# A change to a kernel

A Trainium2 kernel in Tile. Each change is traced through the code before it is run; then its result is given, and at the end why.

## The reference

~~~python
import jax, jax.numpy as jnp
from jax import lax
import numpy as np
D_MODEL = 1024
BATCH = 1
SEQ = 1024
DEPTH = 1
CHUNK = 64
Q_BLOCK = 128
SB_HEADS = 8
SB_HEAD_DIM = 64
SB_WIDTH = SB_HEADS * SB_HEAD_DIM
HG_HEADS = 4
HG_HEAD_DIM = 128
HG_WIDTH = HG_HEADS * HG_HEAD_DIM
N_BRANCH = 2
D_FF = 4 * D_MODEL
IN_COLS = 3 * SB_WIDTH + 4 * HG_WIDTH + N_BRANCH * D_MODEL
EPS = 1e-6
kernel_name = "hybrid_stickbreak_hgrn2_gated_merge"
def rmsnorm(x, g):
    xf = x.astype(jnp.float32)
    y = xf * lax.rsqrt(jnp.mean(xf * xf, axis=-1, keepdims=True) + EPS)
    return y * g.astype(jnp.float32)
def split_heads(t, n_heads):
    b, s, w = t.shape
    return t.reshape(b, s, n_heads, w // n_heads).transpose(0, 2, 1, 3)
def merge_heads(t):
    b, h, s, d = t.shape
    return t.transpose(0, 2, 1, 3).reshape(b, s, h * d)
def stick_breaking_attention(q, k, v):
    b, h, s, dh = q.shape
    nb = s // Q_BLOCK
    scale = dh ** -0.5
    qb = q.reshape(b, h, nb, Q_BLOCK, dh).transpose(2, 0, 1, 3, 4)
    kpos = jnp.arange(s)
    def block(args):
        qi, i = args
        qpos = i * Q_BLOCK + jnp.arange(Q_BLOCK)
        z = jnp.einsum('bhqd,bhkd->bhqk', qi, k) * scale
        mask = kpos[None, :] < qpos[:, None]
        log_beta = jax.nn.log_sigmoid(z)
        log_rem = jnp.where(mask, log_beta - z, 0.0)
        between = lax.cumsum(log_rem, axis=3, reverse=True) - log_rem
        w = jnp.where(mask, jnp.exp(log_beta + between), 0.0)
        return jnp.einsum('bhqk,bhkd->bhqd', w, v)
    out = lax.map(block, (qb, jnp.arange(nb)))
    return out.transpose(1, 2, 0, 3, 4).reshape(b, h, s, dh)
def hgrn2_chunkwise(q, k, v, log_f):
    b, h, s, dk = q.shape
    dv = v.shape[-1]
    nc = s // CHUNK
    def to_chunks(t):
        return t.reshape(b, h, nc, CHUNK, t.shape[-1]).transpose(2, 0, 1, 3, 4)
    qc, kc, vc, gc = to_chunks(q), to_chunks(k), to_chunks(v), to_chunks(log_f)
    causal = jnp.arange(CHUNK)[:, None] >= jnp.arange(CHUNK)[None, :]
    def step(state, inp):
        qi, ki, vi, gi = inp
        bcum = jnp.cumsum(gi, axis=2)
        diff = bcum[:, :, :, None, :] - bcum[:, :, None, :, :]
        decay = jnp.exp(jnp.where(causal[:, :, None], diff, -jnp.inf))
        scores = jnp.einsum('bhtd,bhsd,bhtsd->bhts', qi, ki, decay)
        o = jnp.einsum('bhts,bhse->bhte', scores, vi) \
            + jnp.einsum('bhtd,bhde->bhte', qi * jnp.exp(bcum), state)
        b_last = bcum[:, :, -1:, :]
        k_dec = ki * jnp.exp(b_last - bcum)
        state = jnp.exp(b_last[:, :, 0, :])[..., None] * state \
            + jnp.einsum('bhsd,bhse->bhde', k_dec, vi)
        return state, o
    s0 = jnp.zeros((b, h, dk, dv), jnp.float32)
    _, o = lax.scan(step, s0, (qc, kc, vc, gc))
    return o.transpose(1, 2, 0, 3, 4).reshape(b, h, s, dv)
def hybrid_layer(x, layer, norm1_g, w_in, b_gate, lb_logits, hg_norm_g, w_o_sb, w_o_hg, w_out,
                 norm2_g, w_ff1, w_ff2):
    f32 = jnp.float32
    xn = rmsnorm(x, norm1_g[layer])
    u = xn @ w_in[layer].astype(f32)
    c = np.cumsum([SB_WIDTH, SB_WIDTH, SB_WIDTH, HG_WIDTH, HG_WIDTH, HG_WIDTH, HG_WIDTH, D_MODEL])
    q_sb, k_sb, v_sb, f_raw, i_hg, q_hg, g_hg, gate_sb, gate_hg = jnp.split(u, list(c), axis=-1)
    o_sb = stick_breaking_attention(split_heads(q_sb, SB_HEADS), split_heads(k_sb, SB_HEADS),
                                    split_heads(v_sb, SB_HEADS))
    o_sb = merge_heads(o_sb)
    lb_all = jnp.cumsum(jax.nn.softmax(lb_logits.astype(f32), axis=0), axis=0)
    lb = lb_all[layer]
    sig = jax.nn.sigmoid(f_raw)
    f = lb + (1.0 - lb) * sig
    log_f = jnp.log(f)
    k_hg = (1.0 - lb) * jax.nn.sigmoid(-f_raw)
    o_hg = hgrn2_chunkwise(split_heads(jax.nn.silu(q_hg), HG_HEADS), split_heads(k_hg, HG_HEADS),
                           split_heads(i_hg, HG_HEADS), split_heads(log_f, HG_HEADS))
    o_hg = rmsnorm(o_hg, hg_norm_g[layer].reshape(HG_HEADS, 1, HG_HEAD_DIM))
    o_hg = merge_heads(o_hg) * jax.nn.silu(g_hg)
    bg = b_gate[layer].astype(f32)
    g_a = jax.nn.sigmoid(gate_sb + bg[:D_MODEL])
    g_b = jax.nn.sigmoid(gate_hg + bg[D_MODEL:])
    merged = g_a * (o_sb @ w_o_sb[layer].astype(f32)) + g_b * (o_hg @ w_o_hg[layer].astype(f32))
    h = x.astype(f32) + merged @ w_out[layer].astype(f32)
    hn = rmsnorm(h, norm2_g[layer])
    a = jnp.square(jax.nn.relu(hn @ w_ff1[layer].astype(f32)))
    h = h + a @ w_ff2[layer].astype(f32)
    return h
def setup_inputs(seed: int = 0) -> dict:
    key = jax.random.key(seed)
    ks = jax.random.split(key, 14)
    f32 = jnp.float32
    def nrm(k, shape, fan_in):
        return jax.random.normal(k, shape, f32) * (fan_in ** -0.5)
    return {
        "x": jax.random.normal(ks[0], (BATCH, SEQ, D_MODEL), f32),
        "norm1_g": 1.0 + 0.05 * jax.random.normal(ks[1], (DEPTH, D_MODEL), f32),
        "w_in": nrm(ks[2], (DEPTH, D_MODEL, IN_COLS), D_MODEL),
        "b_gate": 0.05 * jax.random.normal(ks[3], (DEPTH, N_BRANCH * D_MODEL), f32),
        "lb_logits": 0.5 * jax.random.normal(ks[4], (DEPTH + 1, HG_WIDTH), f32),
        "hg_norm_g": 1.0 + 0.05 * jax.random.normal(ks[5], (DEPTH, HG_WIDTH), f32),
        "w_o_sb": nrm(ks[6], (DEPTH, SB_WIDTH, D_MODEL), SB_WIDTH),
        "w_o_hg": nrm(ks[7], (DEPTH, HG_WIDTH, D_MODEL), HG_WIDTH),
        "w_out": nrm(ks[8], (DEPTH, D_MODEL, D_MODEL), D_MODEL),
        "norm2_g": 1.0 + 0.05 * jax.random.normal(ks[9], (DEPTH, D_MODEL), f32),
        "w_ff1": nrm(ks[10], (DEPTH, D_MODEL, D_FF), D_MODEL),
        "w_ff2": nrm(ks[11], (DEPTH, D_FF, D_MODEL), D_FF),
        "final_g": 1.0 + 0.05 * jax.random.normal(ks[12], (D_MODEL,), f32),
    }
def reference(x, norm1_g, w_in, b_gate, lb_logits, hg_norm_g, w_o_sb, w_o_hg, w_out,
              norm2_g, w_ff1, w_ff2, final_g):
    h = x.astype(jnp.float32)
    for layer in range(DEPTH):
        h = hybrid_layer(h, layer, norm1_g, w_in, b_gate, lb_logits, hg_norm_g, w_o_sb, w_o_hg,
                         w_out, norm2_g, w_ff1, w_ff2)
    return rmsnorm(h, final_g).astype(x.dtype)
_drawn_inputs = setup_inputs
def setup_inputs(seed=0):
    import zlib
    import numpy as np
    out = dict(_drawn_inputs(seed))
    spreads = {}
    factors = {'b_gate': 6.422, 'lb_logits': 2.921, 'hg_norm_g': 3.533}
    for name, (base, spread) in spreads.items():
        noise = np.random.default_rng([zlib.crc32(name.encode()), seed]).standard_normal(out[name].shape)
        drawn = base * np.exp(spread * noise) if base else spread * noise
        out[name] = __import__('jax').numpy.asarray(drawn.astype(out[name].dtype))
    for name, factor in factors.items():
        out[name] = (out[name] * factor).astype(out[name].dtype)
    return out
~~~

## The kernel

This version passes the check below. Parts that the changes do not touch are left out, as marked.

~~~python
from collections import deque
from contextlib import ExitStack
import concourse.bass as bass
import concourse.tile as tile
from concourse import mybir
from concourse._compat import with_exitstack
from concourse.masks import make_identity
F32 = mybir.dt.float32
F32R = mybir.dt.float32r
I32 = mybir.dt.int32
U8 = mybir.dt.uint8
AF = mybir.ActivationFunctionType
# ... lines 13 to 17 left out
T = 1024
D = 1024
NT = T // P
# ... lines 21 to 30 left out
C_F, C_I, C_QH, C_GH = 1536, 2048, 2560, 3072
C_GA, C_GB = 3584, 4608
# ... lines 33 to 50 left out
):
# ... lines 52 to 54 left out
    W_IN, W_OSB, W_OHG, W_OUT = w_in[0], w_o_sb[0], w_o_hg[0], w_out[0]
# ... lines 56 to 79 left out
    def after(ins, earlier):
        if earlier is not None and earlier.ins is not ins.ins:
            tc.add_manual_dep(ins.ins, earlier.ins.name, NOSYNC, reason="issue order")
        return ins
    def open_block(name):
# ... lines 85 to 87 left out
        if name == "main":
            lane.ends.append(lane.last)
# ... lines 90 to 92 left out
    def pe(ins):
        lane = lanes[cur[0]]
        for g in lane.gates:
            after(ins, g)
        lane.last = ins
        return ins
# ... lines 99 to 103 left out
    def load(dst, src):
        last_load[0] = after(nc.sync.dma_start(dst, src), last_load[0])
    last_lo, attended, silu = [None], [None], [None]
    turns = {"on": False, "act": None, "dve": None}
    def in_turn(engine, ins):
        if turns["on"]:
            after(ins, turns[engine])
            turns[engine] = ins
        return ins
    hi_behind = [None]
    def hi_copy(dst, src):
        after(in_turn("act", nc.scalar.copy(dst, src)), hi_behind[0])
    def lo_sub(dst, src, hi):
        return in_turn(
# ... lines 118 to 120 left out
    def hi_lo(h, l, src):
        hi_copy(h, src)
        return lo_sub(l, src, h)
# ... lines 124 to 131 left out
        for _ in range(n):
            matmul(warm[:, 0:P], ident, ident, start=True, stop=True)
    keep_warm(10)
    expo = cpool.tile([P, NT], F32, tag="expo", name="expo")
    nc.gpsimd.memset(expo, -0.5)
    xt = []
    def load_x(tb):
        xt.append(slot(f"x{tb}"))
# ... lines 140 to 157 left out
    def turn_vectors(i, j):
        c0, n = (sum(n for _, n in v) for v in (vectors[:i], vectors[i:j]))
# ... lines 160 to 162 left out
        in_turn("dve", nc.vector.tensor_copy(prm[:, c0 : c0 + n], pt[:, :n]))
# ... lines 164 to 198 left out
    last_evac = [None]
    def token_rstd(src, name, scr):
        ssq = small.tile([P, 1], F32, tag="ssq1", name=f"{name}_ss", bufs=4)
        in_turn(
            "act", after(nc.scalar.activation(scr, src, AF.Square, accum_out=ssq), last_evac[0])
# ... lines 204 to 223 left out
    def norm_transpose(acts, half, b0, n, between=None):
# ... lines 225 to 238 left out
        for kt in range(KT):
# ... lines 240 to 246 left out
            in_turn("act", nc.scalar.activation(hi[:, cs], pb, AF.Identity, scale=g))
            in_turn(
# ... lines 249 to 258 left out
    class Quads:
# ... lines 260 to 264 left out
        def fill(self, q, b0, src, name):
            for kp in range(KT // 2):
# ... lines 267 to 277 left out
                last_evac[0] = after(
                    nc.scalar.copy(
                        self.part(self.raw[q, kp], b0, 2), pb.rearrange("p (k t) -> p k t", k=2)
                    ),
                    last_evac[0],
                )
                if q == 0:
                    self.split(1 + kp // 2, kp % 2, self.raw[q, kp], b0, 2)
        def split(self, i, kp, src, pr=0, n=4):
            if (i, kp) not in self.hl:
                self.hl[i, kp] = tuple(slot(f"sq{n_}{i}{kp}", F32R) for n_ in "hl")
            h, l = (self.part(t, pr, n) for t in self.hl[i, kp])
            self.last_lo = hi_lo(h, l, self.part(src, pr, n))
        def sums(self, pr, n, first=True, then=True):
            r = self.raw
            def tt(out, a, b, op):
                after(
# ... lines 295 to 302 left out
            for kp in range(2):
                if pr == 0 and first:
                    self.s1.append(slot(f"sq1{kp}"))
                if first:
# ... lines 307 to 312 left out
        def sum_form(self, i):
# ... lines 314 to 321 left out
            for kp in range(2):
                self.split(i, kp, src[kp])
        def form(self, i, k, c0=0, n=512):
            h, l = self.hl[i, k // 2]
            c = (k % 2) * 512 + c0
            return h[:, c : c + n], l[:, c : c + n]
    class Unit:
        late = False
# ... lines 330 to 338 left out
        def load(self, upto=None):
            self.raw = self.raw or []
            for i, dmas in list(enumerate(self.pieces))[len(self.raw) : upto]:
# ... lines 342 to 344 left out
                    r = wpool.tile([P, 1024], F32, tag="raw", name=f"{self.name}r{i}")
# ... lines 346 to 349 left out
                self.raw.append(r)
        def split(self, upto=None):
            self.load(upto)
            self.hl = self.hl or []
            for i, r in list(enumerate(self.raw))[len(self.hl) : upto]:
                if self.wide:
                    h = slot(f"{self.name}h{i}", F32R)
                    l = slot(f"{self.name}l{i}", F32R)
                else:
                    h = wpool.tile([P, 1024], F32R, tag="whi", name=f"{self.name}h{i}")
                    l = wpool.tile([P, 1024], F32R, tag="wlo", name=f"{self.name}l{i}")
                lo = after(after(hi_lo(h, l, r), last_lo[0]), attended[0])
                if self.name == "wf1":
                    after(lo, silu[0])
                self.hl.append((h, l))
    def cols_unit(name, parts):
        dmas, c = [], 0
        for mat, c0, n in parts:
            dmas.append((c, n, mat[:, c0 : c0 + n].rearrange("(k p) c -> p k c", p=P)))
            c += n
        return Unit(name, [dmas])
    class Stream:
# ... lines 372 to 376 left out
        def add(self, units, body):
            self.jobs.append((units, body))
            return len(self.jobs)
        def _start(self):
            units, body = self.jobs[self.pos]
            for u in units:
                u.split()
            if (self.pos > 0 or self.eager) and not units[-1].late:
                self.prefetch()
            self.gen = body()
        def prefetch(self):
            nxt = []
            for us, _ in self.jobs[self.pos + 1 :]:
                nxt += [u for u in us if u.hl is None]
                if len(nxt) >= 2:
                    break
            if nxt:
                nxt[0].split()
                nxt[0].split_t()
            if len(nxt) > 1:
                nxt[1].load()
# ... lines 398 to 415 left out
    st = Stream()
    def three(ps, wh, wl, xh, xl, first, last, goes_on=False):
        matmul(ps, wh, xh, start=first, stop=False, skip_group_check=goes_on)
        matmul(ps, wh, xl, start=False, stop=False, skip_group_check=goes_on)
        matmul(ps, wl, xh, start=False, stop=last, skip_group_check=goes_on)
    def proj_half(ps, hl, mov, nk, half, wcol=lambda k: k * P, ts=slice(0, 512)):
        wh, wl = hl
        for kt in range(nk):
# ... lines 424 to 426 left out
            if kt % 2 == 1:
                yield
    def proj_jobs(group, acts):
        def body():
            for half in range(2):
                for name, unit, ep in group:
                    ps = bank(f"{name}_{half}")
                    yield from proj_half(ps, unit.hl[0], acts.mov, KT, half)
                    ep(ps, half)
        return st.add([u for _, u, _ in group], body)
    def token_steps(name, unit, acts, tbs, epilogue, lo_last=False):
        for tb in tbs:
            ps = bank(f"{name}_{tb}")[:, 0:256]
            for lo in (False, True) if lo_last else (None,):
                for kt in range(KT):
                    sh, sl = acts.stat(kt, tb)
                    wh, wl = unit.hl[kt // 4]
                    cs = slice((kt % 4) * 256, (kt % 4 + 1) * 256)
                    if lo is None:
                        three(ps, sh, sl, wh[:, cs], wl[:, cs], kt == 0, kt == KT - 1)
                        if kt == 3:
                            yield
                    elif lo:
                        matmul(ps, sh, wl[:, cs], start=False, stop=kt == KT - 1)
                    else:
                        matmul(ps, sh, wh[:, cs], start=kt == 0, stop=False)
                        matmul(ps, sl, wh[:, cs], start=False, stop=False)
                if lo is False:
                    yield
            epilogue(ps, tb)
            yield
    def wide_unit(name, mat, c0):
        return Unit(
            name,
            [
                [
                    (
                        0,
                        256,
                        mat[k * 512 : (k + 1) * 512, c0 : c0 + 256].rearrange(
# ... lines 467 to 474 left out
    xn = Acts("xn")
    def norm1(tbs):
        for tb in tbs:
            t = xt[tb]
            r = token_rstd(t, f"n1_{tb}", slot(f"n1scr{tb}"))
            in_turn(
# ... lines 481 to 484 left out
    def v_epilogue(quad):
        def ep(ps, tb):
# ... lines 487 to 490 left out
            hi_lo(V[:, tb % 2, :, 0, :], V[:, tb % 2, :, 1, :], src)
        return ep
# ... lines 493 to 495 left out
    def qk_epilogue(h):
        def ep(ps, half):
# ... lines 498 to 507 left out
        return ep
    def v_unit(quad):
        return wide_unit(f"wv{quad}", W_IN, C_V + quad * 256)
    def v_job(quad):
        unit = v_unit(quad)
        return st.add(
            [unit], lambda: token_steps(f"pjv{quad}", unit, xn, range(NT), v_epilogue(quad))
# ... lines 515 to 518 left out
    def first_job():
        name, u_qk, ep = qk_item(0)
        u_v = v_unit(0)
        def body():
            v_ep = v_epilogue(0)
            for half, parts in enumerate((((0, 2), (2, 2)), ((0, 4),))):
                ps = bank(f"{name}_{half}")
                for b0, n in parts:
                    ts = slice(b0 * P, (b0 + n) * P)
                    yield from proj_half(ps[:, ts], u_qk.hl[0], xn.mov, KT, half, ts=ts)
                    if b0 + n == 4:
                        ep(ps, half)
                    if half == 0 and b0 > 0:
                        st.prefetch()
                    tb = 4 * half + b0
                    yield from token_steps("pjv0", u_v, xn, range(tb, tb + n), v_ep, tb == 0)
        return st.add([u_qk], body), u_qk, u_v
    j_first, u_qk0, u_v0 = first_job()
    j_qk = {0: j_first}
    for h in range(1, NHS):
        j_qk[h] = proj_jobs([qk_item(h)], xn)
# ... lines 540 to 544 left out
    lastsel, turn_lo = [None], [None]
    def scores(h, qb):
# ... lines 547 to 551 left out
        for s0 in range(0, nk, step):
# ... lines 553 to 555 left out
            for i, Q in enumerate((QH, QL)):
# ... lines 557 to 563 left out
            c0, e = int(s0 == 0), m - (s0 + m == nk)
            nc.scalar.activation(
                rm[:, s0 + c0 - 1 : s0 + m - 1], z[:, c0:m], AF.Sigmoid, scale=-0.125
            )
            nc.scalar.activation(bt[:, s0 : s0 + e], z[:, :e], AF.Sigmoid, scale=0.125)
# ... lines 569 to 573 left out
    def weights(h, qb):
        nk = (qb + 1) * P
        bt, rm = zs[h, qb]
        cut = qb == NT - 1
        parts = ((512, nk - 1), (0, 512)) if cut else ((0, nk - 1),)
        for i, (a, b) in enumerate(parts):
# ... lines 580 to 588 left out
            if i == 1 or (qb == 5 and h in (2,)):
                after(sc, turn_lo[0])
            m = mul(bt[:, a:b], bt[:, a:b], rm[:, a:b])
            if qb == 5:
                after(m, turn_lo[0])
    def turn(h, qb, between):
# ... lines 595 to 610 left out
        if par == 0:
            for t in tiles[-1]:
                after(nc.gpsimd.memset(t[:, (nkb - 1) % 4, qs].bitcast(F32), 0.0), lastsel[0])
        order = list(enumerate(tiles))
        for i, (th, tl) in order[::-1] if qb == NT - 1 else order:
# ... lines 616 to 618 left out
            if qb == NT - 1 and i == 0:
# ... lines 620 to 625 left out
            turn_lo[0] = hi_lo(
# ... lines 627 to 630 left out
    def values(h, qc):
# ... lines 632 to 649 left out
        nc.scalar.copy(tmp[r : r + DHS, :], po[other : other + DHS, :])
# ... lines 651 to 662 left out
    def f_epilogue(h):
        def ep(ps, half):
            pp, k = hg_slot(h, "pp", half), hg_slot(h, "k", half)
            nc.scalar.activation(k, ps, AF.Sigmoid, scale=-1.0)
# ... lines 667 to 671 left out
                out=pp,
                in0=pp,
                scalar1=oml[:, h : h + 1],
                scalar2=lb[:, h : h + 1],
                op0=ALU.mult,
                op1=ALU.add,
            )
        return ep
    def i_job(h):
        unit = wide_unit(f"wi{h}", W_IN, C_I + h * P)
        def ep(ps, tb):
            for j in range(2):
# ... lines 684 to 690 stand in the diff
            nc.scalar.activation(t, ps, AF.Sigmoid)
            silu[0] = mul(t, ps, t)
        return ep
    j_hg = {}
    def hg_jobs(h):
        for key, c0, ep in (
            ("f", C_F, f_epilogue(h)),
            ("q", C_QH, silu_epilogue(h, "q")),
            ("g", C_GH, silu_epilogue(h, "g")),
        ):
            if key == "g" and h % 2 == 0:
                i_job(h)
            u = cols_unit(f"w{key}{h}", [(W_IN, c0 + h * P, P)])
            j_hg[h] = proj_jobs([(f"pj{key}{h}", u, ep)], xn)
# ... lines 705 to 708 left out
    def make_masks():
# ... lines 710 to 716 left out
        def add_mask(l, m_if):
# ... lines 718 to 724 left out
            masks.append(m)
# ... lines 726 to 735 left out
    def hg_levels(h):
        dec, k, q = (hg[h, n] for n in ("pp", "k", "q"))
        sc = hg[h, "sc"] = slot(f"sc{h}")
        def scores_of(name):
            open_block("main")
            banks = []
            for half in range(2):
                S = bank(f"{name}_{half}")
                for c in range(4):
                    cs = slice((4 * half + c) * P, (4 * half + c + 1) * P)
                    matmul(S[:, c * P : (c + 1) * P], k[:, cs], q[:, cs], start=True, stop=True)
                banks.append(S)
            return banks
        def pairs_of(name, n, *products):
# ... lines 750 to 756 stand in the diff
            open_block("main")
            banks = []
            for c0 in range(0, n, 512):
                S = bank(f"{name}_{c0}")
                matmul(S, ones, h_[:, c0 : c0 + 512], start=True, stop=False)
                matmul(S, ones, l_[:, c0 : c0 + 512], start=False, stop=True)
                banks.append(S)
            return banks
        def blocks_of(t, H):
            return t.rearrange("p (n two h) -> p n two h", two=2, h=H)
        def lay(mask, S, H):
            right = sc.rearrange("p (c n two h) -> p c n two h", c=NT, two=2, h=H)[:, :, :, 1]
            m = blocks_of(mask, H)[:, :, 1].unsqueeze(1).to_broadcast([P, NT, P // (2 * H), H])
            nc.vector.copy_predicated(
                right, m, S.rearrange("p (c n h) -> p c n h", c=NT, h=H)
            )
        pairs = pairs_of(f"sd{h}", T, (k, q, 0))
        for _, cs in halves():
            mul(q[:, cs], q[:, cs], dec[:, cs])
        yield
        for l in range(7):
            H = 1 << l
# ... lines 779 to 795 left out
            else:
                open_block("main")
                S = bank(f"sl{h}_{l}")
                for i, s0 in enumerate(c * P + b for c in range(NT) for b in blocks):
# ... lines 800 to 806 left out
            for half_, cs in halves():
                kv, qv, dv = (blocks_of(t[:, cs], H) for t in (k, q, dec))
                left, right = (dv[:, :, i, H - 1 : H] for i in range(2))
                mul(kv[:, :, 0, :], kv[:, :, 0, :], right.to_broadcast([P, n, H]))
                mul(qv[:, :, 1, :], qv[:, :, 1, :], left.to_broadcast([P, n, H]))
                hg_level[0] = mul(right, right, left)
# ... lines 813 to 817 left out
            elif l == 2:
                for m, S in zip(masks[-2:], sums):
# ... lines 820 to 827 left out
            else:
                for i, b in enumerate(blocks):
                    src = S[0:H].rearrange("p (c b t) -> p c b t", c=NT, t=H)[:, :, i, :]
                    nc.scalar.copy(chunks(sc)[b : b + H, :, b + H : b + 2 * H], src)
            yield
    def hg_tail(h):
        dec, k, q, g, v, sc = (hg.pop((h, n)) for n in ("pp", "k", "q", "g", "v", "sc"))
        fc = small.tile([P, NT], F32, tag="fc", name=f"fc{h}")
# ... lines 836 to 838 left out
        for half in range(2):
# ... lines 840 to 844 left out
            nc.scalar.copy(ktk[:, half * 512 : half * 512 + n * P], pk[:, : n * P])
        yield
# ... lines 847 to 868 left out
        yield
        ons = []
        for half in range(2):
# ... lines 872 to 874 left out
            on = slot_n(f"hon{h}_{half}", 512)
# ... lines 876 to 881 left out
            for j in range(4):
                js = slice(j * P, (j + 1) * P)
                nc.scalar.activation(on[:, js], po[:, js], AF.Square, accum_out=ssq[:, j : j + 1])
            rstd = inv_rms(ssq, 4, 1.0 / P, f"hn{h}_{half}")
            mul(chunks(on), chunks(po), rstd.unsqueeze(2).to_broadcast([P, 4, P]))
            ons.append(on)
            yield
        for half, cs in halves():
# ... lines 890 to 902 left out
            yield
        ohg[h] = g
    class Split:
# ... lines 906 to 908 left out
        def put(self, i, src, behind=None):
            h, l = slot(f"{self.name}h{i}", F32R), slot(f"{self.name}l{i}", F32R)
            after(hi_lo(h, l, src), behind)
# ... lines 912 to 925 left out
    def add(out, a, b):
        return nc.vector.tensor_tensor(out=out, in0=a, in1=b, op=ALU.add)
# ... lines 928 to 937 left out
    def out_weight_sums():
# ... lines 939 to 941 left out
        for op, ways in ((ALU.bypass, plain), (ALU.add, summed)):
            for i, src in ways:
                for r in range(4):
                    rs = slice(r * P, (r + 1) * P)
                    after(nc.gpsimd.dma_start(tw[i][rs], src[rs], accum_op=op), lastsel[0])
                    yield
    def gate_bias(which, cb):
        return prm[:, BG + which * KT + cb : BG + which * KT + cb + 1]
    def gate_cols(which, cb):
        c0 = (C_GA, C_GB)[which] + cb * P
        return slice(c0, c0 + P)
    class RawUnit(Unit):
        late = True
# ... lines 955 to 960 left out
        def split(self):
            if self.hl is not None:
                return
            self.load()
            ra, rb = self.raw
            h, l = (
                wpool.tile([P, 1024], F32R, tag=t, name=f"{self.name}{t}") for t in ("whi", "wlo")
            )
            hi_lo(h, l, ra)
            sub(rb, ra, rb)
            sub(rb[:, 512:], rb[:, 512:], rb[:, 0:512])
            self.hl = [(h, l)]
        def split_t(self):
            if len(self.hl) == 1:
                t = slot(f"{self.name}t", F32R)
                self.hl.append((t[:, 0:512], t[:, 512:]))
                hi_lo(*self.hl[1], self.raw[1][:, 512:])
    raw_units = [RawUnit(cb) for cb in range(KT)]
    def raw_job(cb):
        u = raw_units[cb]
        def steps_of(ps, wt, w0, half_, k0, start):
            wh, wl = u.hl[wt]
            for k in range(4):
                c = (w0 + k) * P
                xh, xl = xn.mov(k0 + k, half_)
# ... lines 986 to 988 left out
                if k % 2 == 1:
                    yield
        def body():
            p1, p14, g1 = (half(f"{n}_{cb}") for n in ("p1", "p14", "g1"))
            ps, p4 = bank(f"pga{cb}"), bank(f"pgq{cb}")
            if cb >= 6:
                load_g1(cb - 6)
            yield from steps_of(ps, 0, 0, 0, 0, True)
            hi_behind[0] = nc.scalar.copy(p1, ps)
            nc.scalar.dma_start(pd[cb][:, 0, :], p1)
            if cb == 0:
                u.split_t()
            st.prefetch()
            hi_behind[0] = None
            yield from steps_of(p4, 1, 0, 1, 4, True)
            add(p14, p1, p4)
            if cb == 3 or cb == KT - 1:
                whole_input(1, int(cb == KT - 1))
            nc.gpsimd.dma_start(pd[cb][:, 1, :], p14)
            yield from steps_of(ps, 0, 4, 0, 4, False)
            nc.scalar.activation(g1, ps, AF.Sigmoid, bias=gate_bias(0, cb))
            nc.scalar.dma_start(gd[cb], g1)
            if cb >= 4:
                a_sb.put(cb - 4, osb[cb - 4])
        return st.add([u], body)
# ... lines 1014 to 1019 left out
    def whole_input(i, j):
        for kp in range(2):
            h, l = (t.bitcast(F32) for t in xn.t[i, 2 * j + kp])
            nc.gpsimd.dma_start(l, h, accum_op=ALU.add)
            whole[i, j, kp] = l
    def sum_forms():
        raw = whole
        def split(m, kp, src):
            forms[m, kp] = tuple(slot(f"gs{n}{m}{kp}", F32R) for n in "hl")
            hi_lo(*forms[m, kp], src)
        for j in range(2):
            whole_input(0, j)
        yield from range(WAIT)
        s1, s2 = {}, {}
        for kp in range(2):
            s1[kp], s2[kp] = slot(f"gs1{kp}"), slot(f"gs2{kp}")
            ins = add(s1[kp], raw[1, 0, kp], raw[1, 1, kp])
            if kp == 0:
                after(ins, hg_sum[0])
            yield
            sub(s2[kp], s1[kp], raw[0, 0, kp])
            yield
            split(6, kp, s2[kp])
            yield
        for kp in range(2):
            split(5, kp, s1[kp])
            yield
        for kp in range(2):
            s3 = slot(f"gs3{kp}")
            sub(s3, raw[0, 0, kp], raw[1, 0, kp])
            yield
            split(7, kp, s3)
            yield
        gp[0].load()
        gp[0].load_sums()
        for kp in range(2):
            s4 = slot(f"gs4{kp}")
            sub(s4, raw[0, 1, kp], s2[kp])
            yield
            split(3, kp, s4)
            yield
        yield from range(4)
        gp[0].split()
    def sb_job(cp):
        src = W_OSB[:, cp * 256 : (cp + 1) * 256].rearrange("(k p) c -> p k c", p=P)
        unit = Unit(f"wo0{cp}", [[(0, 256, src)]])
        def body():
            if cp == 0:
                side.append(sum_forms())
            for j in range(2):
                cb = 2 * cp + j
                if 1 < cb + 1 < KT:
                    load_g1(cb + 1)
                g1 = g1r[cb]
                for i, cs in halves():
                    ps = bank(f"pys{cb}_{i}")
                    for _ in proj_half(
                        ps, unit.hl[0], a_sb.mov, 4, i, lambda k: k * 256 + j * P
                    ):
                        next(side[0], None)
                        yield
                    if i == 0:
                        mul(g1, ps, g1)
                        nc.gpsimd.dma_start(yd[cb][:, i, :], g1)
                    else:
                        y = half(f"ys{cb}")
                        nc.scalar.copy(y, ps)
                        nc.scalar.dma_start(yd[cb][:, i, :], y)
        return st.add([unit], body)
    j_raw = []
    hg_jobs(1)
    j_raw.append(raw_job(0))
    hg_jobs(2)
    j_raw.append(raw_job(1))
    j_raw.append(raw_job(2))
# ... lines 1095 to 1097 left out
    class GatePair:
# ... lines 1099 to 1103 left out
                wpool.tile([P, 1024], F32, tag="raw", name=f"wg{cb}r{i}") for i in range(2)
# ... lines 1105 to 1122 left out
        def split(self, behind=None):
            cb = self.cb
            r0, r1 = self.raw
            s0, s1 = slice(0, 512), slice(512, 1024)
            sub(r0[:, s0], r0[:, s1], r0[:, s0])
            sub(r1[:, s0], r1[:, s1], r0[:, s0])
            h, l = (
                wpool.tile([P, 1024], F32R, tag=t, name=f"{t}g{cb}") for t in ("whi", "wlo")
            )
            after(hi_lo(h, l, r1), behind)
            self.w = {6: (h[:, s0], l[:, s0]), 3: (h[:, s1], l[:, s1])}
            sub(r0[:, s1], r1[:, s1], r0[:, s1])
            h, l = (slot(f"tg{n}{cb}", F32R) for n in "hl")
            after(hi_lo(h, l, r0), behind)
            self.w.update({5: (h[:, s0], l[:, s0]), 7: (h[:, s1], l[:, s1])})
            h, l = (half(f"wo{n}{cb}", F32R) for n in "hl")
            hi_lo(h, l, self.wo)
            self.hg = h, l
        def product(self, i, ps, start):
            open_block("fill")
            wh, wl = self.w[i]
            for k in range(4):
                c = k % 2 * 512
                xh, xl = (t[:, c : c + 512] for t in forms[i, k // 2])
                ws = slice(k * P, (k + 1) * P)
                three(ps, wh[:, ws], wl[:, ws], xh, xl, start and k == 0, k == 3, True)
# ... lines 1149 to 1152 left out
                pass
            return ps
        def gate(self, t, which):
            nc.scalar.activation(t, t, AF.Sigmoid, bias=gate_bias(which, self.cb))
        def x6(self):
            self.X = bank(f"gX{self.cb}")
            self.product(6, self.X, True)
            self.u2 = half(f"gu{self.cb}")
            self.u2_sum = add(self.u2, self.p[:, 0:512], self.X)
        def y5(self):
            self.Y = bank(f"gY{self.cb}")
            self.product(5, self.Y, True)
# ... lines 1165 to 1172 stand in the diff
        def late_half(self):
            ps = self.hg_product(1)
            p1, p14, y = self.p[:, 0:512], self.p[:, 512:1024], self.y[:, 512:1024]
            mul(y, y, p14)
            mul(p1, p1, ps)
            add(y, y, p1)
            self.out(1, y)
        def y3(self):
            self.product(3, self.Y, False)
            add(self.u2, self.u2, self.Y)
            self.gate(self.u2, 1)
        def early_half(self):
# ... lines 1185 to 1189 left out
        def out(self, i, y):
            kp, j = self.cb // 2, self.cb % 2
            if i == 0:
                if (0, kp) not in mgs.t:
                    mgs.make(0, kp)
                hi_lo(*(t[:, j * 512 : (j + 1) * 512] for t in mgs.t[0, kp]), y)
# ... lines 1196 to 1215 left out
    def gates():
        for v, n, m in zip(gates_in, gates_in[1:] + [None], gates_in[2:] + [None] * 2):
            v.x6()
            v.y5()
            if n:
                n.split(v.u2_sum)
# ... lines 1222 to 1224 left out
            else:
                out_form["11"].split()
# ... lines 1227 to 1230 left out
    hres = []
# ... lines 1232 to 1234 left out
    def norm2_token(tb):
        hsrc[tb] = slot(f"hn{tb}")
        parts = 2 if tb == NT - 1 else 1
        cuts = [slice(i * D // parts, (i + 1) * D // parts) for i in range(parts)]
        sums = []
        for i, cs in enumerate(cuts):
            ssq = small.tile([P, 1], F32, tag="ssq1", name=f"n2_{tb}_ss{i}", bufs=4)
            after(
                nc.scalar.activation(
                    hsrc[tb][:, cs], hres[tb][:, cs], AF.Square, accum_out=ssq
                ),
                last_evac[0],
            )
            sums.append(ssq)
        r = inv_rms(sums, 1, 1.0 / D, f"n2_{tb}")
        yield
        for cs in cuts:
            turn_dve(
                nc.vector.scalar_tensor_tensor(
                    out=hsrc[tb][:, cs], in0=hres[tb][:, cs], scalar=r, in1=g2b[0][:, cs],
                    op0=ALU.mult, op1=ALU.mult,
                )
            )
        hd[tb] = dram(f"hd{tb}", [P, D])
        after(nc.gpsimd.dma_start(hd[tb], hres[tb]), last_power[0])
    def out_unit(name, src):
        pieces = [src[i * 256 : (i + 1) * 256, :].rearrange("(k p) c -> p k c", p=P) for i in range(2)]
# ... lines 1262 to 1279 stand in the diff
            c = k % 2 * 512
            sh, sl = (t[:, c + tb * P : c + (tb + 1) * P] for t in merged[a][k // 2])
            wh, wl = (t[:, c : c + 512] for t in out_form[w].hl[k // 2])
            three(ps, sh, sl, wh, wl, start and k == 0, k == 3, True)
    def rows(tb):
        return slice((tb + 4) % NT * P, ((tb + 4) % NT + 1) * P)
    left, right = slice(0, 512), slice(512, 1024)
    oW, oX, oY = {}, {}, {}
    def turn_dve(ins):
        in_turn("dve", ins)
    def out_start():
        merged["11"] = [mgs.t[0, kp] for kp in range(2)]
        merged["12"] = [mgs.t[0, kp] for kp in range(2, 4)]
        for tb in range(NT):
            hres.append(slot(f"h{tb}"))
        for tb in range(4):
            load(hres[4 + tb], X[rows(4 + tb), :])
            if tb == 0:
# ... lines 1298 to 1311 stand in the diff
            turn_dve(add(h, h, oW[tb]))
            if tb == 0:
                out_operands(["3"])
            if tb == 1:
                out_operands(m=["3"])
        for tb in range(4):
            oX[tb] = bank(f"pwX{tb}")
            out_product(oX[tb], "2", "2", tb, True)
            h = hres[4 + tb][:, right]
            turn_dve(sub(h, h, oX[tb]))
            nc.gpsimd.dma_start(hres[tb], X[rows(tb), :], accum_op=ALU.add)
            if tb == 0:
                out_operands(["4"])
            if tb == 1:
                out_operands(m=["a"])
        for tb in range(4):
            out_product(oX[tb], "3", "3", tb, False)
            h = hres[tb][:, right]
            turn_dve(sub(h, h, oX[tb]))
            if tb == 0:
                out_operands(["1"])
            if tb == 1:
                out_operands(m=["1"])
            if tb > 1:
                pairs[tb - 2].load()
        for tb in range(4):
            u = pairs[tb % 2]
            (u.split if tb < 2 else u.sums)()
            out_product(oX[tb], "a", "4", tb, False)
            h = hres[tb][:, left]
            turn_dve(add(h, h, oX[tb]))
            if tb == 2:
                out_operands(["22"])
            if tb == 3:
                out_operands(m=["4"])
    def out_block_done(tb):
# ... lines 1348 to 1352 left out
        h = hres[tb][:, right]
# ... lines 1354 to 1359 left out
    class UpPair:
        def __init__(self, j):
            self.j = j
        def load(self):
            self.raw = []
            for i in range(2):
# ... lines 1366 to 1368 left out
                    r = wpool.tile([P, 1024], F32, tag="raw", name=f"w1_{self.j}r{i}")
# ... lines 1370 to 1372 left out
                self.raw.append(r)
        def split(self):
            j = self.j
            r0, r1 = self.raw
            if j == 3:
                c_ = slot(f"b11{j}", F32R).rearrange("p (n k c) -> p n k c", n=2, k=4)
                c_h, c_l = c_[:, 0], c_[:, 1]
            else:
                c_h, c_l = (
                    half(f"b11{n}{j}", F32R).rearrange("p (k c) -> p k c", k=4) for n in "hl"
                )
            hi_lo(c_h, c_l, r0[:, :, 0:P])
            d_h, d_l = (
                wpool.tile([P, 1024], F32R, tag=t, name=f"{t}u{j}").rearrange(
                    "p (k c) -> p k c", k=4
                )
                for t in ("whi", "wlo")
            )
            hi_lo(d_h, d_l, r1)
            self.w = {
                1: (c_h, c_l),
                2: (d_h[:, :, 0:P], d_l[:, :, 0:P]),
                3: (d_h[:, :, P:], d_l[:, :, P:]),
            }
# ... lines 1397 to 1403 left out
        def sum_hi(self, i):
# ... lines 1405 to 1410 left out
            return nc.scalar.copy(h, self.raw[i])
# ... lines 1412 to 1417 left out
        def product(self, i, ps, start, stop=False, c0=0, n=512, ks=range(4)):
            open_block("fill")
            wh, wl = self.w[i]
            for k in ks:
                xh, xl = hn.form(i, k, c0, n)
                three(
                    ps[:, c0 : c0 + n], wh[:, k], wl[:, k], xh, xl, start and k == 0, k == 3, True
                )
        def put(self, m, t, n=1):
            dst = ad[self.j // 2][:, m - 1 : m - 1 + n, self.j % 2, :]
            nc.sync.dma_start(dst, t.rearrange("p (m t) -> p m t", m=n))
        def w1(self, c0=0, n=512):
# ... lines 1430 to 1437 stand in the diff
                self.a11 = half(f"a11_{self.j}")
                relu_square(self.a11, self.W)
                self.put(3, self.a11)
        def x6(self):
            self.X = bank(f"pX{self.j}")
            self.product(6, self.X, True)
            self.u2 = half(f"u2_{self.j}")
            add(self.u2, self.p1, self.X)
        def y5(self):
            self.Y = bank(f"pY{self.j}")
            self.product(5, self.Y, True)
        def x7(self):
            self.product(7, self.X, False)
            self.a22 = half(f"a22_{self.j}")
            add(self.a22, self.p1, self.X)
            add(self.a22, self.a22, self.Y)
            relu_square(self.a22, self.a22)
            self.put(4, self.a22)
        def x4(self):
            self.product(4, self.X, False, True)
            add(self.p1, self.p1, self.X)
            self.s12 = slot(f"s12_{self.j}")
            add(self.s12[:, 0:512], self.a11, self.a22)
            relu_square(self.p1, self.p1)
        def x4_end(self):
            add(self.s12[:, 512:1024], self.p1, self.a22)
            self.put(1, self.s12, 2)
            sub(self.p1, self.p1, self.a11)
            self.put(6, self.p1)
        def y3(self):
            self.product(3, self.Y, False, True)
            add(self.u2, self.u2, self.Y)
# ... lines 1470 to 1477 left out
    def prepare(j):
        if j < NPAIR:
            u = pairs[j]
            u.load()
            u.split()
# ... lines 1483 to 1485 left out
    def mlp_up():
# ... lines 1487 to 1492 left out
        u.w1()
# ... lines 1494 to 1501 left out
        for j in range(3, NPAIR):
            o, v = pairs[j - 1], pairs[j]
            prepare(j + 1)
            v.w1()
# ... lines 1506 to 1538 left out
    def half_ssq(tb, n):
        ssq = small.tile([P, 1], F32, tag=f"fss{n}", name=f"fss{tb}_{n}", bufs=8)
        scr = half(f"fsc{tb}_{n}")
        nc.scalar.activation(
            scr, hres[tb][:, n * 512 : (n + 1) * 512], AF.Square, accum_out=ssq
# ... lines 1544 to 1553 left out
    def finish_tokens(tb, earlier=None):
# ... lines 1555 to 1557 left out
        parts = 2 if tb == NT - 1 else 1
# ... lines 1559 to 1562 left out
        ):
            if tb % 2 == 1 and n == 0:
                nc.scalar.mul(y[:, cs], hres[tb][:, cs], r)
            else:
                after(
                    nc.vector.scalar_tensor_tensor(
                        out=y[:, cs], in0=hres[tb][:, cs], scalar=r, in1=gfb[0][:, cs],
# ... lines 1570 to 1573 left out
            q = nc.gpsimd if tb % 2 == 0 else nc.scalar if tb == NT - 1 and n == 0 else nc.sync
# ... lines 1575 to 1586 left out
        s_, raw = {}, {}
        for m, b0, b1, _ in GROUPS[gi]:
# ... lines 1589 to 1592 left out
                    t = wpool.tile([P, 1024], F32, tag="raw", name=f"w2_{i}{q}")
# ... lines 1594 to 1604 left out
    def down_split(i):
# ... lines 1606 to 1608 left out
        s_, raw = din.pop(i)
        ops[i] = []
        for n_, (m, b0, b1, sign) in enumerate(GROUPS[gi]):
# ... lines 1612 to 1623 left out
            hi_lo(th, tl, src)
            sh, sl = (two_rows(slot(f"s{n}{tag}", F32R)) for n in "hl")
            hi_lo(sh, sl, s_[m])
            ops[i].append((m, sh, sl, th, tl))
# ... lines 1628 to 1637 left out
    def land(m, tb):
        for q, sign in LANDS[m]:
            h = hres[2 * tb + int(q[0]) - 1]
            cs = slice((int(q[1]) - 1) * 512, int(q[1]) * 512)
            ins = (add if sign > 0 else sub)(h[:, cs], h[:, cs], pmb[m, tb])
        return ins
    def mlp_down():
        for i, (gi, c) in enumerate(steps):
# ... lines 1646 to 1656 left out
            else:
# ... lines 1658 to 1664 left out
                finish_tokens(NT - 1)
            if i < NT - 1:
                for tb in (0, 1) if i == 0 else (i + 1,):
                    hres[tb] = slot(f"hb{tb}")
                    load(hres[tb], hd[in_half(tb)])
# ... lines 1670 to 1672 left out
            if last and c < 4:
# ... lines 1674 to 1677 left out
                mul(hres[2 * c + 1][:, 0:512], hres[2 * c + 1][:, 0:512], gfb[0][:, 0:512])
    for tb in (0, 1):
# ... lines 1680 to 1686 left out
    for tb in range(3, NT):
        load_x(tb)
    load_vectors(1, 6)
    turns["on"] = True
    norm1((0, 1))
    turn_vectors(0, 1)
    u_qk0.split()
    open_block("main")
    keep_warm(3)
    norm_transpose(xn, 0, 0, 2, lambda: keep_warm(2))
    st.advance(4, 1)
    u_v0.split()
    norm1((2, 3))
    st.advance(3, 1)
    norm_transpose(xn, 0, 2, 2)
    st.advance(5, 1)
    norm1(range(4, NT))
    st.advance(4, 1)
    norm_transpose(xn, 1, 0, 4)
    turns["on"] = False
    turn_vectors(1, 6)
    lower_bounds()
    st.advance(11, j_qk[0])
    scores(*items[0])
    weights(*items[0])
    st.advance(1, j_qk[0])
    scores(*items[1])
    st.finish(j_qk[0])
# ... lines 1715 to 1719 left out
    for i, it in enumerate(items):
        if i + 1 < len(items):
            weights(*items[i + 1])
        if i + 2 < len(items):
            st.finish(j_qk[items[min(i + 4, len(items) - 1)][0]])
# ... lines 1725 to 1728 left out
        st.advance(want - done, j_hg[1])
        done = want
        before = ready.popleft() if ready else None
# ... lines 1732 to 1735 left out
        if i == len(items) - 2:
            attended[0] = turn_lo[0]
        if it[1] != NT - 1:
            between()
        if r:
            ready.append(r)
# ... lines 1742 to 1744 left out
    st.finish(j_hg[0])
    FILL = (3.75, 3.3, 2.8, 2.6, 3)
    owed = 0.0
    for h in range(NHG + 1):
# ... lines 1749 to 1752 left out
        while going:
            going = False
            for g in (lev, tail):
                if next(g, StopIteration) is not StopIteration:
                    going = True
                    owed += FILL[h]
                    st.advance(int(owed), upto)
                    owed -= int(owed)
        if h + 1 < NHG:
            st.finish(j_hg[h + 1])
# ... lines 1763 to 1765 left out
    st.finish(j_sb[3])
    gates_in[1].load()
    gates()
    first = pairs[:2]
    turns["on"], turns["act"], turns["dve"] = True, None, None
    out_start()
    g2b[0] = slot("g2b")
    load(g2b[0], norm2_g[0].partition_broadcast(P))
    sides = {}
    def norm_from(tb):
        sides[tb] = norm2_token(tb)
        next(sides[tb])
    def norm_to(tb):
        for _ in sides[tb]:
            pass
    for tb in range(NT):
        out_block_done(tb)
        norm_from(tb)
# ... lines 1784 to 1794 stand in the diff
    hn.fill(1, 2, hsrc, "hn")
    first[0].w2()
    first[1].w2()
    for u in first:
        last_evac[0] = after(u.sum_hi(1), last_evac[0])
    hn.sums(2, 2, then=False)
    first[0].sum_lo(1)
    hn.sum_form(6)
    after(first[1].sum_lo(1), hn.last_lo)
    for u in first:
        u.x6()
    first[0].sum_split(0)
    hn.sum_form(5)
    first[1].sum_hi(0)
    after(first[1].sum_lo(0), hn.last_lo)
    for u in first:
        u.y5()
    hn.sum_form(7)
    for u in first:
        u.x7()
    hn.sums(0, 4, first=False)
    hn.sum_form(4)
    pairs[2].split()
# ... lines 1818 to 1826 left out
def kernel(**inputs):
# ... lines 1828 to 1834 left out
    for name in _INS:
        a = _np.ascontiguousarray(inputs[name])
        arrays[f"in_{name}_dram"] = a
        args.append(
            nc.dram_tensor(
# ... lines 1840 to 1842 left out
    for i, (shape, dtype) in enumerate(_OUTS):
        dt = _mybir.dt.from_np(_np.dtype(dtype))
        args.append(nc.dram_tensor(f"out_{i}_dram", shape, dt, kind="ExternalOutput").ap())
# ... lines 1846 to 1850 left out
~~~

## The check

Each version is built for the chip and then run in the instruction-level simulator with its race detector on. The run must end, and the outputs must be finite and agree with the reference within bounds. A version can fail by a data race, a semaphore race, a deadlock, NaN or inf, wrong values, a read of memory that it has not written, or a refusal by the build. The simulator fills memory that was never written with NaN and refuses most reads of bytes that still belong to an earlier tile. Tile gives a tile its slot at its first write; tiles of one tag take their slots in the order in which the code first writes them, while other ready work may be reordered; a deadlock over slots is found when the kernel is built.

## Change 1, to the kernel above

~~~diff
--- before.py
+++ after.py
@@ -684,7 +684,13 @@
                 if tb == 0:
                     hg[h + j, "v"] = slot(f"v{h + j}")
                 nc.scalar.copy(hg[h + j, "v"][:, tb * P : (tb + 1) * P], ps[:, j * P : (j + 1) * P])
-        return st.add([unit], lambda: token_steps(f"pji{h}", unit, xn, range(NT), ep))
+        unit.late = h == 0
+        def body():
+            for i, _ in enumerate(token_steps(f"pji{h}", unit, xn, range(NT), ep)):
+                yield
+                if unit.late and i == 3:
+                    st.prefetch()
+        return st.add([unit], body)
     def silu_epilogue(h, key):
         def ep(ps, half):
             t = hg_slot(h, key, half)
@@ -750,7 +756,7 @@
             t, h_, l_ = (slot_n(f"{name}_{x}", n, d) for x, d in zip("xhl", (F32, F32R, F32R)))
             for (a, b, w), (i, cs) in zip(products, halves()):
                 mul(t[:, cs].rearrange("p (n c) -> p n c", c=w) if w else t[:, 0:n], a, b)
-            after(hi_lo(h_, l_, t), attended[0] if "sd0" in name else None)
+            after(hi_lo(h_, l_, t), turn_lo[0] if "sd0" in name else None)
             return name, n, h_, l_
         def sums_of(pairs):
             name, n, h_, l_ = pairs
@@ -1165,8 +1171,8 @@
         def x7(self):
             self.product(7, self.X, False)
             p1, p14 = self.p[:, 0:512], self.p[:, 512:1024]
+            add(p1, p1, self.Y)
             add(p1, p1, self.X)
-            add(p1, p1, self.Y)
             add(p14, p14, self.X)
             self.gate(p1, 1)
             self.gate(p14, 0)
@@ -1262,18 +1268,25 @@
         return Unit(f"wout{name}", [[(0, 512, t)] for t in pieces], wide=True)
     out_form = {"11": out_unit("11", out_block(0, 0))}
     merged = {}
-    def out_operands(w=(), m=(), raw=()):
+    def out_operands(w=(), m=(), behind=False):
         for n in w:
             out_form[n] = out_unit(n, tw[int(n)] if len(n) == 1 else out_block(int(n[0]) - 1, int(n[1]) - 1))
             out_form[n].split()
         for n in m:
             merged[n] = []
+            raw = []
             for kp in range(2):
                 r = slot(f"m{n}r{kp}")
                 load(r.rearrange("p (k t) -> p k t", k=2), fd[n][kp])
                 h, l = slot(f"m{n}h{kp}", F32R), slot(f"m{n}l{kp}", F32R)
-                hi_lo(h, l, r)
                 merged[n].append((h, l))
+                raw.append(r)
+            def split(n=n, raw=raw):
+                for (h, l), r in zip(merged[n], raw):
+                    hi_lo(h, l, r)
+            if behind:
+                return split
+            split()
     def out_product(ps, a, w, tb, start):
         open_block("fill")
         for k in range(4):
@@ -1298,14 +1311,18 @@
                 out_operands(["21"])
             oW[tb] = bank(f"pwW{tb}")
             out_product(oW[tb], "11", "11", tb, True)
-            nc.scalar.activation(hres[tb][:, right], oW[tb], AF.Identity, scale=-1.0)
-            nc.scalar.copy(hres[tb][:, left], oW[tb])
+            for ins in (
+                nc.scalar.activation(hres[tb][:, right], oW[tb], AF.Identity, scale=-1.0),
+                nc.scalar.copy(hres[tb][:, left], oW[tb]),
+            ):
+                in_turn("act", ins)
             h = hres[4 + tb][:, right]
             turn_dve(sub(h, h, oW[tb]))
             if tb == 0:
                 out_operands(["2"])
             if tb == 1:
-                out_operands(m=["2"])
+                m2 = out_operands(m=["2"], behind=True)
+        m2()
         for tb in range(4):
             out_product(oW[tb], "12", "21", tb, False)
             h = hres[4 + tb][:, left]
@@ -1430,8 +1447,9 @@
             if c0 == 0:
                 self.W = bank(f"pW{self.j}")
                 self.p1 = half(f"p1_{self.j}")
-            self.product(1, self.W, True, False, c0, n)
-            last_evac[0] = nc.scalar.copy(self.p1[:, c0 : c0 + n], self.W[:, c0 : c0 + n])
+            self.product(1, self.W, c0 == 0, False, c0, n)
+            if c0 + n == 512:
+                last_evac[0] = nc.scalar.copy(self.p1, self.W)
         def w2(self, c0=0, n=512, ks=range(4)):
             self.product(2, self.W, False, True, c0, n, ks)
             if c0 + n == 512:
@@ -1784,11 +1802,14 @@
         if tb > 0:
             norm_to(tb - 1)
         if tb in (4, 6):
+            turns["on"] = tb == 4
             hn.fill(0, tb - 4, hsrc, "hn")
+            turns["on"] = True
     turns["on"] = False
     pairs[2].load()
+    first[0].w1(0, 256)
     hn.fill(1, 0, hsrc, "hn")
-    first[0].w1()
+    first[0].w1(256, 256)
     norm_to(NT - 1)
     first[1].w1()
     hn.sums(0, 2, then=False)
~~~

### Trace

1. Hunks in order.
 a. `i_job`: sets `unit.late = h == 0` and wraps `token_steps` in a body that calls `st.prefetch()` after step 3. Touches wpool tags "raw", "whi", "wlo".
 b. `pairs_of`: for "sd0", the ordering edge of the low half comes from `turn_lo[0]` instead of `attended[0]`.
 c. `GatePair.x7`: adds `self.Y` to `p1` before `self.X`. Banks gX, gY.
 d. `out_operands`: drops `raw`, adds `behind`; both loads come before the splits, which sit in a closure.
 e. `out_start`: both evacuations of `oW[tb]` join the "act" turn; the split of m "2" moves after the tb loop.
 f. `w1`: `start` becomes `c0 == 0`, with one copy at the end of the bank.
 g. Token loop: turns are off during the fill at tb 6; `first[0].w1` is cut into columns 0:256 and 256:512 around `hn.fill(1, 0, ...)`.

2. Hunk a. Does the wrapper change the step count that `st.advance` relies on? `token_steps` yields at `kt == 3` and after `epilogue`, two per tb, 16 in all. The wrapper yields once for each, so 16 remain. Index 3 is the second yield of tb 1; prefetch runs on the next resume, still inside the job. `_start` skips its own prefetch because `not units[-1].late` is false for wi0. For h=2 `late` is False and the inner call never fires.

3. Could the following job then find its weights missing? `_start` begins with `for u in units: u.split()`, and `split` loads what is absent, so even an unprefetched unit is written before it is read. During the body `self.pos` is this job, as in `first_job` and `raw_job`, whose bodies also call `st.prefetch()`. wg0 may already be loaded; `split` enumerates from `len(self.hl)` and `load` from `len(self.raw)`, so nothing is written twice. The "raw"/"whi"/"wlo" requests stay in stream order: wg0's split, then the next load. Lines 398 to 415, which hold `advance`, are left out.

4. Hunk b. Can the new edge point forward? `turn_lo[0]` is whatever `hi_lo` returned in the latest `turn` already traced, hence an earlier instruction in code; `after` also skips None and self. `attended[0]` was a copy of the same variable taken at `len(items) - 2`. The edge is NOSYNC and runs from earlier to later code, so it cannot close a cycle with data dependencies. It only delays the low half of sd0.

5. Hunk c. At `x7`, Y holds product 5 (`y5`, start True). `y3` accumulates into Y afterwards, so moving the read of Y ahead of X still reads the same partial sum. X is read after product 7 as before. Each add has one PSUM input, since `p1` is an SBUF slice. The sum changes by fp32 rounding only.

6. Hunk d. Is the closure bound rightly? `def split(n=n, raw=raw)` fixes both per iteration; `merged[n]` already holds two (h, l) pairs. Without `behind`, `split()` runs at once for every n. With `behind`, the return happens in the first iteration, and the sole such call passes one name, "2". All printed callers use `w` or `m`; none passes `raw=`.

7. Could the changed slot order starve? First writes were r0, h0, l0, r1, h1, l1; now r0, r1, h0, l0, h1, l1. Before: three live, r0 freed leaves two, then three more, peak 5. Now: four live, r0 freed leaves three, then h1 and l1, peak 5. So the minimal demand is equal. `slot`'s definition is left out.

8. Hunk e, the run. tb 0: split of "21", product, evacuations, sub, split of "2". tb 1: product, evacuations, sub, loads of m2r0 and m2r1. tb 2 and 3: product, evacuations, sub. Then `m2()` makes the four h/l tiles. The first reader of `merged["2"]` is `out_product(oX[tb], "2", "2", ...)`, two loops down, after the "12","21" loop. Written before read.

9. Is there a cycle between the "act" and "dve" chains? Both chains follow code order. `m2`'s scalar copies wait behind the evacuations of tb 3, which need products of "11" only; those weights were split in `gates`, and `merged["11"]` is `mgs.t[0, 0..1]`. Nothing before tb 3's evacuation needs m2's halves. The subsequent "12" product into `oW[tb]` is ordered behind the evacuation's read by Tile's own tracking. No back edge.

10. Hunk g, turns. With `turns["on"]` False at tb 6, `hi_lo` in `fill` simply gains no turn edge; the old chain heads remain and later instructions attach to them. Data order does not come from turns, so removing edges opens no race.

11. Does `w1(0, 256)` read tokens not yet filled? `form(1, k)` reads `hl[1, k // 2]`. `fill` with q == 0 splits into index `1 + kp // 2`, so kp 0 and 1 make `hl[1]`; b0 = 0 at tb 4 and b0 = 2 at tb 6 cover all four blocks. Both precede the new call, and `fill(1, 0)` contributes nothing to form 1. The weights `w[1]` come from `u.split` in `out_start`.

12. Hunk f, the bits. First call: k = 0 with start True on columns 0:256 clears the whole 2 KiB bank's bits, writes, and accumulates through k = 3. Second call: start False on 256:512. Are those columns stale? The Trainium skill's PSUM page states that a first matmul clears bits over the entire bank for the quadrants written, and that a later group on disjoint columns without the flag overwrites where bits are clear. All 128 output partitions are written, so every quadrant is cleared. At k = 0 the first of the three matmuls overwrites, the rest add. Had start been True in the second call, it would have cleared the first half's bits before `w2` accumulated; `c0 == 0` prevents that. `three(..., True)` skips the group check.

13. Is `p1` complete for its readers? `nc.scalar.copy(self.p1, self.W)` runs when c0 + n = 512: once for the split call, once for `first[1].w1()` and other full calls. `p1` is first read in `x6`, later. `w2` accumulates into W after that copy by write-after-read tracking.

14. Can holding pW0 across `fill(1, 0)` deadlock banks? pW0 and pW1 were already both held across `fill(1, 2)`, whose banks turn over as the scalar copies drain. During `fill(1, 0)` only pW0 is held, fewer than that. The fill's copies chain on `last_evac[0]` from the earlier fill, not on pW0's copy, so no wait loops back. `bank` itself is left out, along with the transposes in `fill`; slots come from a free pool.

15. Weighing: no fault was found. The riskiest new access is the start-False write to columns 256:512 of pW0, closed by `self.product(1, self.W, c0 == 0, False, c0, n)` together with bank-wide clearing. Next in risk is bank or slot pressure in unseen allocation lines, which would show as a deadlock. The forecast is a pass.

Verdict before the run: it passes the check (chance of passing: 82 in 100).

### Result

The version passed the check. It also gave the right result on a Trainium2 chip.

## Why change 1 passed

A near version gave wrong values:

~~~text
output 0 (1, 1024, 1024): relative error 4.273e-02 (under 2e-2 is asked for); farthest at (0, 536, 21): 0.7475228905677795 for 0.2279232144355774
~~~

From that version to this one:

~~~diff
--- before.py
+++ after.py
@@ -1448,6 +1448,7 @@
                 self.W = bank(f"pW{self.j}")
                 self.p1 = half(f"p1_{self.j}")
-            self.product(1, self.W, True, False, c0, n)
-            last_evac[0] = nc.scalar.copy(self.p1[:, c0 : c0 + n], self.W[:, c0 : c0 + n])
+            self.product(1, self.W, c0 == 0, False, c0, n)
+            if c0 + n == 512:
+                last_evac[0] = nc.scalar.copy(self.p1, self.W)
         def w2(self, c0=0, n=512, ks=range(4)):
             self.product(2, self.W, False, True, c0, n, ks)
~~~

The riskiest place is PSUM bank `pW0`, now filled by `first[0].w1(0, 256)` and `first[0].w1(256, 256)`. The line that keeps it right is `self.product(1, self.W, c0 == 0, False, c0, n)`. Only the first call starts a group. As the Trainium skill's PSUM page states, a starting matmul clears the written-bits of the whole 2 KiB bank in the quadrants it writes, not only of its columns. So columns 256:512 are already clear, and the second call's first matmul overwrites them without `first_mm`.

The near version passes `True` in both calls. Its second start clears the bits of columns 0:256, which hold product 1. Then `self.product(2, self.W, False, True, c0, n, ks)` in `w2` overwrites those columns, so `a11` there loses product 1. `p1` escapes, because its left half was copied out earlier. The data stays finite and nothing is raised, hence relative error 4.273e-02. The farthest token, 536, is 512 + 24; under `rows`, block 0 is tokens 512 to 639, likely inside the damaged 256 columns. The change of copy, from two pieces to one, moves the read but does not repair the bits.

The trace in hindsight. The forecast was right. Step 12 decided it: it named the bank-wide clear, the overwrite of 256:512, and said that a second start "would have cleared the first half's bits before `w2` accumulated", which the near run bears out. Recounted: 16 yields in step 2, peak 5 tiles both ways in step 7, `hl[1]` from kp 0 and 1 in step 11. Steps 3, 5, 7 and 14 rested partly on left-out lines: `advance`, the order inside `gates`, `slot` and `bank`. The pass settles the doubts over slot and bank pressure for this build.

To carry over. When one PSUM bank's group is cut into column pieces that a later product still accumulates onto, check that only the first matmul issued in that bank carries the start flag, because the clear reaches the whole bank in the quadrants written.
